# A change to a kernel

A Trainium2 kernel in raw Bass. Each change is traced through the code before it is run; then its result is given, and at the end why.

## The inputs

From the reference program:

~~~python
D_MODEL = 1024
BATCH = 1
SEQ = 256
DEPTH = 4
N_MIXERS = 3
BLOCK = 128
N_BUCKETS = 32
MAX_DISTANCE = 128
N_BIAS_CH = 16
DA_HEADS = 8
DA_QK_DIM = 64
DA_V_DIM = 2 * DA_QK_DIM
SB_HEADS = 16
SB_DIM = D_MODEL // SB_HEADS
SW_Q_HEADS = 16
SW_KV_HEADS = 4
SW_DIM = 64
SW_WINDOW = 128
D_FF = 2752
CONV_W = 3
EPS = 1e-6
NEG = -1e30
N_A = (DEPTH + 2) // 3
N_B = (DEPTH + 1) // 3
N_C = DEPTH // 3
DEPTH_2 = 1
D_MIX = D_MODEL
N_ATTN_HEADS = 8
ATTN_HEAD_DIM = 64
D_ATTN = N_ATTN_HEADS * ATTN_HEAD_DIM
D_POOL = D_MIX - D_ATTN
POOL_WINDOWS = (2, 4, 8, 16)
N_POOL_GROUPS = len(POOL_WINDOWS)
POOL_GROUP_DIM = D_POOL // N_POOL_GROUPS
D_IN = 3 * D_ATTN + D_POOL
MOBA_BLOCK = 256
MOBA_TOPK = 3
Q_CHUNK = 32
N_MEM = 256
XA_HEADS = 4
XA_HEAD_DIM = D_MODEL // XA_HEADS
D_FF_2 = 2816
MACARON_WEIGHT = 0.5
RMS_EPS = 1e-6
_drawn_inputs = setup_inputs
def setup_inputs(seed=0):
    out = dict(first_inputs(seed))
    for name, value in second_inputs(seed + 1).items():
        if name != "x":
            out[name + "_2"] = value
    return out
def setup_inputs(seed=0):
    import zlib
    import numpy as np
    out = dict(_drawn_inputs(seed))
    spreads = {}
    factors = {'sw_sinks': 4.658}
    for name, (base, spread) in spreads.items():
        noise = np.random.default_rng([zlib.crc32(name.encode()), seed]).standard_normal(out[name].shape)
        drawn = base * np.exp(spread * noise) if base else spread * noise
        out[name] = __import__('jax').numpy.asarray(drawn.astype(out[name].dtype))
    for name, factor in factors.items():
        out[name] = (out[name] * factor).astype(out[name].dtype)
    return out
~~~

## The kernel

This version passes the check below. Parts that the changes do not touch are left out, as marked.

~~~python
import math
from contextlib import ExitStack
import numpy as np
import concourse.bass as bass
from concourse import mybir
P = 128
T = 256
D = 1024
KC = D // P
QB = T // P
BW = 256
BE = KC * BW
RING = 3
DEPTH = 4
F1, F2 = 2752, 2816
NSTEP = 11
NLOOP, LSTEPS = 2, 4
PE_NLOOP, PE_LSTEPS = 3, 2
NCH = 2 * NSTEP
HD = 64
N_BUCKETS, MAX_DIST = 32, 128
NEG = -1e30
EPS = 1e-6
TW = 384
# ... lines 25 to 28 left out
G_ATTN, G_FFN, G_FINAL = 0, 4, 8
(G_FFN1_PRE, G_FFN1_POST, G_MIX_PRE, G_MIX_POST, G_XA_PRE, G_MEM, G_XA_POST, G_FFN2_PRE,
 G_FFN2_POST) = range(9, 18)
# ... lines 32 to 39 stand in the diff
    def prep(src, gain, a, r):
        out.append(dict(kind="prep", src=src, gain=gain, act=a, fill=c["fill"][a], stat=c["stat"], tree=c["tree"],
                        x=c["x"], r=r))
        c["fill"][a] += 1
        c["tree"] += 1
        c["stat"] += 1
        return c["stat"] - 1
    def lin(a, blocks, stat=None, r=0, r_of=None):
        c["roots"] += stat is not None
        out.append(dict(kind="lin", r_of=stat if r_of is None else r_of, act=a, fill=c["fill"][a] - 1, n=c["n"],
                        u=c["u"], blocks=blocks, stat=stat, r=r,
                        roots=c["roots"], x=c["x"], y=c["y"]))
        c["n"] += len(blocks)
        if blocks[0][0] == "proj":
            c["x"] += 4
        elif blocks[0][0] == "y":
            c["y"] += 4
        else:
            c["u"] += len(blocks)
    def attend(kind, a, heads, **kw):
        out.append(dict(kind=kind, act=a, fill=c["fill"][a], sg=c["sg"], kg=c["kg"], u=c["u"], heads=heads, y=c["y"],
                        stat=c["stat"], **kw))
        c["fill"][a] += 1
        if kind == "soft":
            c["sg"] += heads // 2
        if kw.get("diff") is not None:
            c["y"] += 8
# ... lines 67 to 73 stand in the diff
        c["u"] += NCH
        c["f"] += NCH
        c["hd"] += NSTEP
        c[dst] += 4
    def scale_x(src, gain, weight):
        bank = 4 if out[-1]["kind"] == "ffn" else 3
        out.append(dict(kind="post", bank=bank, src=src, gain=gain, weight=weight, stat=c["stat"], x=c["x"], y=c["y"],
                        added=c["added"]))
        c["added"] += 4 if src == "y" else 0
        c["stat"] += 1
# ... lines 84 to 124 left out
    for before, ph in zip(out, out[1:]):
# ... lines 126 to 128 left out
    for i, ph in enumerate(out):
# ... lines 130 to 134 left out
def model_kernel(nc, io, out):
    phases, total = plan()
    NBLOCKS = total["n"]
    rT_count = {n: i + 1 for i, n in enumerate(ph["n"] for ph in phases
                                               if ph["kind"] == "lin" and any(b[0] == "v" for b in ph["blocks"]))}
    ok_count = {sg: i + 1 for i, sg in enumerate(ph["sg"] for ph in phases if ph["kind"] == "soft" and not ph.get("cross"))}
    ok_count["cnt"] = 5
    tree_of = {ph["stat"]: ph["tree"] for ph in phases if ph["kind"] == "prep"}
    with ExitStack() as ctx:
        def sb(name, shape, dt=F32):
            return ctx.enter_context(nc.sbuf_tensor("sb_" + name, shape, dt))
        def sem(name):
            return ctx.enter_context(nc.semaphore(name))
        raw = sb("raw", [P, RING, BE])
        w_hi = sb("w_hi", [P, RING, BE], F32R)
        w_lo = sb("w_lo", [P, RING, BE], F32R)
# ... lines 151 to 158 left out
        bias = sb("bias", [P, 16, T])
# ... lines 160 to 175 left out
        hh = sb("hh", [P, 4, T], F32R)
        hl = sb("hl", [P, 4, T], F32R)
# ... lines 178 to 181 left out
        hid = work[:, 2560:3072].rearrange("p (c t) -> p c t", c=2)
# ... lines 183 to 187 left out
        memT = bias[:, 0:8, :]
# ... lines 189 to 194 left out
        sq = qT
# ... lines 196 to 198 left out
        inv_cnt = bias[:, 8:12, :]
        table_sb = v[0:16, 0, 0:TW]
# ... lines 201 to 207 stand in the diff
        s_first = sem("s_first")
        s_cin = sem("s_cin")
# ... lines 210 to 217 left out
        s_tab_out = sem("s_tab_out")
        s_bias_in = sem("s_bias_in")
        s_bias_ok = sem("s_bias_ok")
        s_lam = sem("s_lam")
        s_memT = sem("s_memT")
# ... lines 223 to 230 stand in the diff
        u_free = sem("u_free")
        x_ready = sem("x_ready")
        y_ready = sem("y_ready")
        y_scaled = sem("y_scaled")
# ... lines 235 to 241 stand in the diff
        r_ready = sem("r_ready")
        rT_done = sem("rT_done")
# ... lines 244 to 250 left out
        hh_ready = sem("hh_ready")
        hl_ready = sem("hl_ready")
        scores_ready = sem("scores_ready")
        biased = sem("biased")
# ... lines 255 to 287 left out
        s_out = sem("s_out")
        block = ctx.enter_context(nc.Block())
# ... lines 290 to 299 stand in the diff
            return ph["n"] + (2 * NSTEP + s0 if s0 >= NSTEP - 2 else 3 * s0 + 6)
        def turn_lag(ph):
# ... lines 302 to 306 left out
        def cols(ph, s0):
            return (ph["F"] - (NSTEP - 1) * 2 * P) // 2 if s0 == NSTEP - 1 else P
        def ffn_steps(eng, up, down):
            up(0, 0)
            up(1, 0)
            with eng.Fori(0, NLOOP) as i:
                for d in range(LSTEPS):
                    up(d + 2, LSTEPS * i)
                    down(d, LSTEPS * i)
            up(NSTEP - 1, 0)
            for s in range(NSTEP - 3, NSTEP):
                down(s, 0)
        @block.sync
        def _(sp):
            def load(a, s, dst, src):
                if a >= RING:
                    wait_block(sp, a - RING, s)
                sp.dma_start(dst, src).then_inc(raw_ready[a % RING], 16)
            def slot(a, k):
                return raw[:, a % RING, :].rearrange("p (k n) -> p k n", k=k)
            def small_loads():
                sp.wait_ge(s_rows, 2)
                sp.dma_start(gain_rows[4:8, :], io["ffn_norm"]).then_inc(s_gin, 16)
                sp.dma_start(gain_rows[8:9, :], io["final_norm"].unsqueeze(0)).then_inc(s_gin, 16)
# ... lines 331 to 345 left out
                sp.dma_start(sink[:, :], io["sw_sinks"].to_broadcast([P, 16])).then_inc(s_misc, 16)
                sp.dma_start(poolw[:, :, :], io["pool_w_2"][0].rearrange("g c d -> c g d")).then_inc(s_misc, 16)
            sp.dma_start(x_rows, io["x"][0].rearrange("(b p) d -> p b d", p=P)).then_inc(s_xin, 16)
            for ph in phases:
                if ph["kind"] == "lin":
                    for i, (_, (w, l), c0, _) in enumerate(ph["blocks"]):
                        if ph["n"] + i == RING:
                            small_loads()
                        src = io[w][l][:, c0:c0 + BW].rearrange("(k p) n -> p k n", p=P)
                        load(ph["n"] + i, 0, slot(ph["n"] + i, KC), src)
                elif ph["kind"] == "ffn":
                    def up(s0, s, ph=ph):
                        n = cols(ph, s0)
                        for part in range(2):
                            w, l, c0 = ph["up"][part]
                            b = up_block(ph, s0, part)
                            src = io[w][l][:, bass.ds(c0 + 2 * P * s0 + 2 * P * s, 2 * n)]
                            load(b, s, slot(b, KC)[:, :, 0:2 * n], src.rearrange("(k p) n -> p k n", p=P))
                    def down(s0, s, ph=ph):
                        n = cols(ph, s0)
                        w, l = ph["down"]
                        b = down_block(ph, s0)
                        src = io[w][l][bass.ds(2 * P * s0 + 2 * P * s, 2 * n), :]
                        load(b, s, slot(b, 2)[0:n, :, :], src.rearrange("(k p) n -> p k n", p=n))
                    ffn_steps(sp, up, down)
                elif ph.get("moba"):
                    moba_lo = 8 * (ph["fill"] + 1)
                elif ph.get("src") == "mem":
# ... lines 374 to 376 left out
            sp.dma_start(out[0].rearrange("(b p) d -> p b d", p=P), x_rows).then_inc(s_out, 16)
            sp.wait_ge(s_out, 16)
# ... lines 379 to 391 stand in the diff
                ins = pool.tensor_scalar(inv_cnt[:, g, :], dist, float(2 << g), None, ALU.min)
            ins.then_inc(s_bias_ok, 1)
        @block.gpsimd
        def _(pool):
            links = [0]
            def link(ins):
# ... lines 398 to 411 stand in the diff
            link(pool.memset(ident[:, :], 0.0))
            pool.affine_select(out=ident[:, :], in_=ident[:, :], compare_op=ALU.not_equal, fill=1.0, base=0,
                               pattern=[[-1, P]], channel_multiplier=1).then_inc(s_const, 1)
            pool.memset(ones[:, :], 1.0).then_inc(s_const, 1)
            link(pool.memset(upper[:, :], 1.0))
            pool.affine_select(out=upper[:, :], in_=upper[:, :], compare_op=ALU.is_ge, fill=0.0, base=0,
                               pattern=[[-1, P]], channel_multiplier=1).then_inc(s_const, 1)
            link(pool.memset(one_col[:, :], 0.0))
# ... lines 420 to 463 stand in the diff
                    if ph["n"] == 0:
                        pool.wait_ge(s_bias_in, 16)
                        mask_bias()
                elif kind == "soft":
                    for g in range(ph["heads"] // 2):
                        pool.wait_ge(rs_ready, ph["sg"] + g + 1)
                        if g >= 2:
                            pool.wait_ge(pt_done, ph["sg"] + g - 1)
# ... lines 472 to 475 left out
                elif kind == "stick":
                    for half in range(2):
# ... lines 478 to 481 left out
                        for g in range(4):
                            pool.wait_ge(a_exp, ph["kg"] + 4 * half + g + 1)
# ... lines 484 to 517 stand in the diff
            if warmed[0]:
                act.wait_ge(warm_done, warmed[0])
            warmed[0] += 1
            act.activation(warm_out[:, :], ones[:, 0:1], func).then_inc(warm_done, 1)
        def softmax_act(act, ph):
            G = ph["heads"] // 2
# ... lines 524 to 527 left out
            if ph["sg"] == 0:
# ... lines 529 to 532 left out
            def exps(g):
                sg = ph["sg"] + g
                act.wait_ge(negmax, sg + 1)
# ... lines 536 to 543 left out
            def copy_pt(g):
                sg = ph["sg"] + g
                act.wait_ge(pt_done, sg + 1)
                if g >= 2:
                    act.wait_ge(pv_done, sg - 1)
# ... lines 549 to 552 left out
            def out_hi(g):
                sg = ph["sg"] + g
                act.wait_ge(pv_done, sg + 1)
                if ph.get("diff") is not None:
                    act.activation(y[:, g, :], UB[2 + g % 2][:, 0:T], ACT.Copy).then_inc(y_ready, 1)
                    act.activation(sq[:, g, :], UB[2 + g % 2][:, 0:T], ACT.Square).then_inc(sub_sq, 1)
# ... lines 559 to 587 left out
        def stick_act(act, ph):
            a = ph["act"]
            for half in range(2):
# ... lines 591 to 603 left out
                for g in range(4):
                    t = tbuf[:, 2 * g:2 * g + 2, :]
                    act.wait_ge(t_exp, k0 + g + 1)
                    act.activation(t, t, ACT.Ln, bias=1.0).then_inc(t_ln, 1)
# ... lines 608 to 616 left out
        def _(act):
            act.dma_start(first_rows, io["attn_norm"]).then_inc(s_first, 16)
            def split(a, s=0):
                if a >= NBLOCKS:
                    return
                act.wait_ge(raw_ready[a % RING], 16 * (a // RING + 1) + 16 * s)
                if a >= RING:
                    act.wait_ge(blocks_done, a - RING + 1 + RING * s)
                act.activation(w_hi[:, a % RING, :], raw[:, a % RING, :], ACT.Copy).then_inc(hi_ready, 1)
            def root(si, bank=3, mul=1.0):
                act.wait_ge(ss_done, si + 1)
                if si >= 1:
                    act.wait_ge(r_ready, si)
# ... lines 630 to 636 left out
            def square_pair(src, i):
                act.activation(sq[:, 2 * i:2 * i + 2, :], src[:, 2 * i:2 * i + 2, :], ACT.Square).then_inc(sq_ready, 1)
            def prep_pair(ph, i):
                act.wait_ge(x_ready, ph["x"] - 4 + i + 1)
# ... lines 641 to 648 left out
            for ph in phases[1:]:
                kind = ph["kind"]
# ... lines 651 to 654 left out
                elif kind == "post":
                    warm(act, ACT.Sqrt)
                    for i in range(4):
# ... lines 658 to 660 left out
                        else:
                            act.wait_ge(x_ready, ph["x"] - 4 + i + 1)
# ... lines 663 to 683 left out
                elif kind == "ffn":
                    def up(s0, s, ph=ph):
                        b = up_block(ph, s0, 0)
                        if s0 == 0 and "ahead" not in ph:
                            split(b + 2)
                        split(b + 3, s)
                        if s0 == 0:
                            root(ph["stat"])
                        n = cols(ph, s0)
                        def newest_tap(c):
                            if ph["conv"] is None:
                                return
                            u = ph["u"] + 2 * s0 + c
                            f = ph["f"] + 2 * s0 + c
                            act.wait_ge(u_free, u + 1 + 2 * s)
                            if f >= 2:
                                act.wait_ge(hid_ready, f - 1 + 2 * s)
                            for h in range(2):
                                at = (2 * s0 + c) * 32
                                rw, rb = (ph["conv"] * 3 + 2) * 2 + h, 24 + ph["conv"] * 2 + h
                                act.activation(acc[0:n, c, h, :], us[0:n, c, h, :], ACT.Identity,
                                               scale=cw[0:n, bass.ds(at + rw + 64 * s, 1)],
                                               bias=cw[0:n, bass.ds(at + rb + 64 * s, 1)]).then_inc(conv_acc, 1)
                        newest_tap(0)
                        split(b + 4, s)
                        newest_tap(1)
                        for c in range(2):
                            f = ph["f"] + 2 * s0 + c
                            if ph["conv"] is not None:
                                act.wait_ge(conv_t0, 2 * f + 1 + 4 * s)
                                src = acc[0:n, c, 0, :]
                            else:
                                act.wait_ge(u_free, ph["u"] + 2 * s0 + c + 1 + 2 * s)
                                act.wait_ge(hid_ready, f - 1 + 2 * s)
                                src = us[0:n, c, 0, :]
                            act.activation(sil[0:n, c, :], src, ACT.Silu).then_inc(sil_ready, 1)
                        for c in range(2):
                            if c == 0 and s0 >= 2:
                                act.wait_ge(blocks_done, down_block(ph, s0 - 2) + 1 + 3 * s)
                            act.wait_ge(hid_ready, ph["f"] + 2 * s0 + c + 1 + 2 * s)
                            act.activation(hh[0:n, 2 * (s0 % 2) + c, :], hid[0:n, c, :], ACT.Copy).then_inc(hh_ready, 1)
                    def down(s0, s, ph=ph):
                        if s0 < NSTEP - 1:
                            split(down_block(ph, s0) + 3, s)
# ... lines 728 to 732 left out
        def _(pe):
# ... lines 734 to 740 left out
            def square_total(si):
                pe.wait_ge(sq_sum, tree_of[si] + 1)
                if si >= 1:
                    pe.wait_ge(sd_ready, si)
                pe.matmul(DB[3][:, 0:T], ones[:, :], sq[:, 0, :], start=True, stop=True, skip_group_check=True)\
                    .then_inc(ss_done, 1)
            def square_total_by_chunk(ph):
                pe.wait_ge(sd_ready, ph["stat"])
                for c in range(KC):
                    pe.wait_ge(sq_ready, 4 * ph["stat"] + c // 2 + 1)
# ... lines 751 to 753 left out
            def linear(ph):
# ... lines 755 to 757 left out
                for i, (typ, _, _, _) in enumerate(ph["blocks"]):
# ... lines 759 to 763 left out
                    elif i == 0:
                        pe.wait_ge(act_lo[a], 8 * (ph["fill"] + 1))
# ... lines 766 to 792 left out
            def ffn(ph):
                a = ph["act"]
                def up(s0, s):
                    n = cols(ph, s0)
                    for part in range(2):
                        b = up_block(ph, s0, part)
                        wait_block(pe, b, s)
                        wh, wl = weights(b, KC)
                        first_block = s0 == 0 and part == 0
                        order = ([(c, k) for k in range(KC) for c in range(2)] if first_block
                                 else [(c, k) for c in range(2) for k in range(KC)])
                        for c, k in order:
                            u = ph["u"] + 2 * s0 + c
                            if part == 0 and k == 0:
                                pe.wait_ge(u_free, u - 3 + 2 * s)
                            if first_block and (c, k) == (1, 0):
                                pe.wait_ge(x_ready, ph["x"] - 2)
                            if first_block and c == 0:
                                pe.wait_ge(act_hi[a], 8 * ph["fill"] + k + 1)
                                pe.wait_ge(act_lo[a], 8 * ph["fill"] + k + 1)
                            cs = slice(c * n, c * n + P)
                            ins = product(UB[u % 4][:, part * T:(part + 1) * T], wh[:, k, cs], wl[:, k, cs],
                                          a_hi[a][:, k, :], a_lo[a][:, k, :], k == 0 and part == 0, k == KC - 1)
                            if part == 1 and (c, k) == (0, KC - 1):
                                ins.then_inc(half_done, 1)
                        ins.then_inc(blocks_done, 1)
                        if s0 == 0 and part == 1:
                            square_total(ph["stat"])
                def down(s0, s):
                    n = cols(ph, s0)
                    b = down_block(ph, s0)
                    wait_block(pe, b, s)
                    wh, wl = weights(b, 2)
                    last = s0 == NSTEP - 1
                    order = ([(k, m) for i in range(4) for k in range(2) for m in (2 * i, 2 * i + 1)] if last
                             else [(k, m) for k in range(2) for m in range(KC)])
                    for k, m in order:
                        at = 2 * (s0 % 2) + k
                        if m == 0:
                            pe.wait_ge(hl_ready, ph["f"] + 2 * s0 + k + 1 + 2 * s)
                        first = first_down and s0 == 0 and k == 0 and m % 2 == 0
                        ins = product(DB[m // 2][:, (m % 2) * T:(m % 2 + 1) * T], wh[0:n, k, m * P:(m + 1) * P],
                                      wl[0:n, k, m * P:(m + 1) * P], hh[0:n, at, :], hl[0:n, at, :], first,
                                      last and k == 1)
                        if last and k == 1 and m in (1, 3, 5):
                            ins.then_inc(bank_done, 1)
                    ins.then_inc(blocks_done, 1)
# ... lines 840 to 859 left out
            def softmax(ph):
# ... lines 861 to 863 left out
                def scores(g):
                    if g == 0:
                        pe.wait_ge(u_free, ph["u"])
                    if g >= 2:
                        pe.wait_ge(biased, ph["sg"] + g - 1)
# ... lines 869 to 883 left out
                def turn(g):
                    pe.wait_ge(diag_ready, ph["sg"] + g + 1)
                    if g >= 1:
                        pe.wait_ge(pt_ready, ph["sg"] + g)
# ... lines 888 to 894 left out
                def values(g):
                    pe.wait_ge(pt_ready, ph["sg"] + g + 1)
# ... lines 897 to 899 left out
                    elif cross:
                        if g >= 1:
                            pe.wait_ge(act_lo[a], 8 * ph["fill"] + 4 * g)
                    elif g >= 2:
                        pe.wait_ge(act_lo[a], 8 * ph["fill"] + g - 1)
# ... lines 905 to 942 left out
                if ph.get("moba"):
                    pe.wait_ge(win_ok, 4)
                    pe.wait_ge(s_misc, 48)
                    pe.wait_ge(biased, ph["sg"] + G)
                    for g in range(4):
                        src = (win_a, win_b)[g % 2][:, g, :]
# ... lines 949 to 951 left out
            def stick(ph):
                a = ph["act"]
                for half in range(2):
# ... lines 955 to 984 left out
                    def values(g):
                        pe.wait_ge(a_ready, k0 + g + 1)
                        if half:
                            pe.wait_ge(act_lo[a], 8 * ph["fill"] + g + 1)
# ... lines 989 to 1016 left out
            def setup_rest():
                pe.wait_ge(s_tab_in, 32)
                pe.wait_ge(x_ready, 4)
# ... lines 1020 to 1024 left out
                for j in range(NCH):
                    at = j * P if j < NCH - 1 else (NCH - 2) * P + last
# ... lines 1027 to 1029 left out
                for c in range(KC):
                    at = NSTEP * 32 + (c % 4) * NG
# ... lines 1032 to 1053 left out
            pe.wait_ge(x_ready, total["x"])
            for c in range(KC):
                for q in range(QB):
                    at = q * D + c * P
                    ins = pe.transpose(DB[at // 512][:, at % 512:at % 512 + P], x[:, c, q * P:(q + 1) * P], ident[:, :])
            ins.then_inc(s_outT, 1)
        @block.vector
        def _(dve):
            links = [0]
            def link(ins):
                links[0] += 1
# ... lines 1065 to 1074 stand in the diff
                dve.wait_ge(r_ready, si + 1)
            def pairs(ap):
                return ap.rearrange("p (c t) -> p c t", c=2)
            def linear(ph):
                def take(i):
                    typ, _, _, j = ph["blocks"][i]
                    b, u = ph["n"] + i, ph["u"] + i
                    if typ == "v" and ("v" not in (t[0] for t in ph["blocks"][:i])):
                        if ph["n"] == 0:
                            dve.wait_ge(s_tab_out, 16)
# ... lines 1085 to 1093 left out
                    elif typ == "kdup":
                        for g in range(4):
                            for h in range(2):
                                ins = dve.tensor_tensor(kT[h * HD:(h + 1) * HD, g, :],
# ... lines 1098 to 1105 left out
                    elif typ == "proj":
                        xs = x[:, 2 * j:2 * j + 2, :]
                        dve.tensor_tensor(xs, pairs(o), xs, ALU.add).then_inc(x_ready, 1)
                    elif typ == "y":
                        dve.tensor_copy(y[:, 2 * j:2 * j + 2, :], pairs(o)).then_inc(y_ready, 1)
                for i in range(len(ph["blocks"])):
# ... lines 1112 to 1125 left out
                    if ph["blocks"][0][0] == "pool" and 2 <= i < 7:
# ... lines 1127 to 1129 left out
            def lo_pair(ph, src, i):
                a = ph["act"]
                for c in (2 * i, 2 * i + 1):
                    dve.wait_ge(act_hi[a], 8 * ph["fill"] + c + 1)
                    dve.scalar_tensor_tensor(out=a_lo[a][:, c, :], in0=src[:, c, :],
# ... lines 1135 to 1140 stand in the diff
                        dve.wait_ge(s_memT, i + 1)
# ... lines 1142 to 1147 stand in the diff
                    if i and "then" in ph:
                        lo_pair(ph["then"], x, i - 1)
                if "then" in ph:
                    lo_pair(ph["then"], x, 3)
            def post(ph):
                if "ahead" in ph:
                    split(ph["ahead"])
                invert(ph["stat"], 0)
                r = r_all[:, 0, :]
                def finish(i):
                    for c in (2 * i, 2 * i + 1):
                        g = gains[:, c, ph["gain"]:ph["gain"] + 1]
                        dst = x if ph["src"] == "x" else y
                        ins = dve.scalar_tensor_tensor(out=dst[:, c, :], in0=dst[:, c, :], scalar=g, in1=r, op0=ALU.mult,
                                                       op1=ALU.mult)
                    ins.then_inc(y_scaled if ph["src"] == "y" else x_ready, 1)
                chunk_pairs(ph, finish)
            def ffn(ph):
                def up(s0, s):
                    b = up_block(ph, s0, 0)
                    if s0 == 0 and "ahead" not in ph:
                        split(b + 2)
                    split(b + 3, s)
                    if s0 == 0:
                        invert(ph["stat"], 0)
                    n = cols(ph, s0)
                    def take(c):
                        f, u = ph["f"] + 2 * s0 + c, ph["u"] + 2 * s0 + c
                        if c == 0:
                            dve.wait_ge(half_done, ph["hd"] + s0 + 1 + s)
                        else:
                            dve.wait_ge(blocks_done, b + 2 + 3 * s)
                        if f >= 2:
                            dve.wait_ge(hid_ready, f - 1 + 2 * s)
                        dve.tensor_tensor(us[0:n, c, :, :], pairs(UB[u % 4])[0:n], both(r_all[0:n, 0, :]), ALU.mult)\
                            .then_inc(u_free, 1)
                    def older_taps(c):
                        if ph["conv"] is None:
                            return
                        f = ph["f"] + 2 * s0 + c
                        at = (2 * s0 + c) * 32
                        for tap, done in ((1, conv_t1), (0, conv_t0)):
                            sh = 2 - tap
                            for h in range(2):
                                dve.wait_ge(conv_acc if tap else conv_t1, 2 * f + h + 1 + 4 * s)
                                rw = (ph["conv"] * 3 + tap) * 2 + h
                                dve.scalar_tensor_tensor(
                                    out=acc[0:n, c, h, sh:T], in0=us[0:n, c, h, 0:T - sh],
# ... lines 1196 to 1201 stand in the diff
                    older_taps(1)
                    for c in range(2):
                        f = ph["f"] + 2 * s0 + c
                        if ph["conv"] is not None:
                            dve.wait_ge(conv_t0, 2 * f + 2 + 4 * s)
                        dve.wait_ge(sil_ready, f + 1 + 2 * s)
                        if f >= 2:
# ... lines 1209 to 1217 stand in the diff
                        dve.wait_ge(bank_done, 3 * ph["index"] + i + 1)
                    else:
                        dve.wait_ge(blocks_done, ph["n"] + 3 * NSTEP)
                    if ph["dst"] == "x":
# ... lines 1222 to 1227 stand in the diff
                G = ph["heads"] // 2
                a = ph["act"]
# ... lines 1230 to 1232 left out
                def maxima(g):
                    sg = ph["sg"] + g
                    dve.wait_ge(scores_ready, sg + 1)
                    if g >= 4:
                        dve.wait_ge(pt_done, sg - 3)
                    S = PS[:, 2 * (g % 2):2 * (g % 2) + 2, 0:W]
                    p = prob_of(ph, g)
# ... lines 1240 to 1246 stand in the diff
                                                 in1=tab, op0=ALU.mult, op1=ALU.add).then_inc(biased, 1)
                    dve.wait_ge(biased, sg + 1)
                    small = sm_small[:, g % 2]
                    dve.tensor_reduce(small[:, 0, 0:2], p[:, :, 0:A], AX_X, ALU.max)
                    link(dve.tensor_reduce(small[:, 0, 2:4], p[:, :, A:W], AX_X, ALU.max))
                    if ph.get("sink"):
                        sk = both(sink[:, 2 * g:2 * g + 2])
                        mx = small[:, 0, :].rearrange("p (a b) -> p a b", a=2)
                        link(dve.tensor_tensor(mx, mx, sk, ALU.max))
                        dve.tensor_tensor(small[:, 4, :].rearrange("p (a b) -> p a b", a=2), sk, mx, ALU.subtract)
                    dve.tensor_scalar(small[:, 1, :], small[:, 0, :], -1.0, None, ALU.mult).then_inc(negmax, 1)
                def sums(g):
                    sg = ph["sg"] + g
                    dve.wait_ge(exp_ready, sg + 1)
                    if g >= 2:
                        dve.wait_ge(diag_ready, sg - 1)
# ... lines 1263 to 1271 left out
                def out_lo(g):
                    if cross:
                        for i in range(4):
                            c = 4 * g + i
                            dve.wait_ge(act_hi[a], 8 * ph["fill"] + c - c % 2 + 2)
                            dve.tensor_tensor(a_lo[a][:, c, :], UB[2 + i // 2][:, (i % 2) * T:(i % 2 + 1) * T],
                                              a_hi[a][:, c, :].bitcast(F32), ALU.subtract).then_inc(act_lo[a], 1)
                    elif ph.get("diff") is None:
                        dve.wait_ge(act_hi[a], 8 * ph["fill"] + g + 1)
                        dve.tensor_tensor(a_lo[a][:, g, :], UB[2 + g % 2][:, 0:T], a_hi[a][:, g, :].bitcast(F32),
                                          ALU.subtract).then_inc(act_lo[a], 1)
                if ph["sg"] == 0:
                    lambdas()
                if not cross:
                    dve.wait_ge(s_bias_ok, ok_count[ph["sg"]])
# ... lines 1287 to 1294 left out
                if ph.get("diff") is not None:
# ... lines 1296 to 1298 left out
                    def head_lo(i):
                        c = slice(2 * i, 2 * i + 2)
                        dve.wait_ge(act_hi[a], 8 * ph["fill"] + 2 * i + 2)
# ... lines 1302 to 1315 left out
                if moba:
                    for g in range(4):
                        dve.wait_ge(act_hi[a], 8 * ph["fill"] + 4 + 2 * (g // 2) + 2)
# ... lines 1319 to 1322 left out
            def window_step(i):
                if i == 0:
                    dve.wait_ge(s_bias_ok, ok_count["cnt"])
                    link(dve.reciprocal(inv_cnt, inv_cnt))
                if i < 4:
                    src, dst, sh = (pin if i == 0 else (win_b, win_a)[i % 2]), (win_a, win_b)[i % 2], 1 << i
# ... lines 1329 to 1332 left out
                for g in range(4):
                    w = (win_a, win_b)[g % 2][:, g, :]
                    link(dve.tensor_tensor(w, w, inv_cnt[:, g, :], ALU.mult))
                    dve.tensor_tensor(w, w, pin[:, g, :], ALU.subtract).then_inc(win_ok, 1)
            def stick(ph):
                a = ph["act"]
                for half in range(2):
# ... lines 1340 to 1357 left out
                    for g in range(4):
                        c = 4 * half + g
                        dve.wait_ge(act_hi[a], 8 * ph["fill"] + c + 1)
                        dve.tensor_tensor(a_lo[a][:, c, :], UB[g][:, 0:T], a_hi[a][:, c, :].bitcast(F32), ALU.subtract)\
                            .then_inc(act_lo[a], 1)
            def setup_rest():
                dve.wait_ge(s_setup_pe, 6)
                dve.tensor_copy(table_sb, DB[0][0:16, 0:TW]).then_inc(s_tab, 1)
                dve.wait_ge(s_setup_pe, 7)
                dve.tensor_copy(cw[:, :].rearrange("p (a b) -> p a b", a=2), PS[:, 1:3, 0:NSTEP * 32]).then_inc(s_conv, 1)
# ... lines 1368 to 1373 left out
                dve.tensor_reduce(lam_s[:, :].rearrange("p (a b) -> p a b", a=2), prod, AX_X, ALU.add).then_inc(s_lam, 1)
            def lambdas():
# ... lines 1376 to 1379 left out
                for j, l in enumerate((0, 3)):
                    e = lam_s[:, 2 * j:2 * j + 2]
                    link(dve.tensor_tensor(lam_fac[:, j, 1:2], e[:, 1:2], e[:, 0:1], ALU.subtract))
                    for c in (3, 1):
                        link(dve.tensor_scalar(lam_fac[:, j, c:c + 1], lam_fac[:, j, 1:2], -lambda_init(l), None, ALU.add))
# ... lines 1385 to 1391 left out
            for i in range(4):
                dve.wait_ge(s_setup_pe, i + 2)
                dve.tensor_copy(x[:, 2 * i:2 * i + 2, :], pairs(DB[i])).then_inc(x_ready, 1)
            dve.wait_ge(s_gain, 1)
            split(0)
# ... lines 1397 to 1403 stand in the diff
                dve.tensor_copy(x_rows.rearrange("p b d -> p (b d)")[:, i * 512:(i + 1) * 512], DB[i]).then_inc(s_outc, 1)
_INS = ["x", "rel_bias", "attn_norm", "ffn_norm", "w_o", "da_w_qkv", "da_lambda", "da_subln", "sb_w_qkv", "sw_w_qkv",
        "sw_sinks", "ffn_w_up", "ffn_conv_w", "ffn_conv_b", "ffn_w_down", "final_norm", "mem_2", "ffn1_pre_g_2",
        "ffn1_w_gate_2", "ffn1_w_up_2", "ffn1_w_down_2", "ffn1_post_g_2", "mix_pre_g_2", "w_in_2", "pool_w_2",
# ... lines 1408 to 1414 stand in the diff
    bucket = np.where(dist < half, dist, np.minimum(large, N_BUCKETS - 1))
    return (np.arange(N_BUCKETS)[:, None] == bucket[None, :]).astype(np.float32)
def kernel(**inputs):
# ... lines 1418 to 1421 left out
    for name in _INS + ["bucket_of_distance"]:
        a = bucket_of_distance() if name == "bucket_of_distance" else np.ascontiguousarray(inputs[name])
        arrays[f"in_{name}"] = a
        io[name] = nc.dram_tensor(f"in_{name}", a.shape, mybir.dt.from_np(a.dtype), kind="ExternalInput").ap()
    out = nc.dram_tensor("out_0", (1, T, D), F32, kind="ExternalOutput").ap()
# ... lines 1427 to 1429 left out
~~~

## The check

Each version is built for the chip and then run in the instruction-level simulator with its race detector on. The run must end, and the outputs must be finite and agree with the reference within bounds. A version can fail by a data race, a semaphore race, a deadlock, NaN or inf, wrong values, a read of memory that it has not written, or a refusal by the build. The simulator fills memory that was never written with NaN and refuses most reads of bytes that still belong to an earlier tile.

## Change 1, to the kernel above

~~~diff
--- before.py
+++ after.py
@@ -32,8 +32,6 @@
 G_POOL, G_SUBLN, NG = 18, 19, 21
 def lambda_init(layer):
     return 0.8 - 0.6 * math.exp(-0.3 * layer)
-def dve_splits(n):
-    return 2 * (n // RING) + min(n % RING, 1) + 1
 def plan():
     c = dict(n=0, u=0, f=0, stat=0, tree=0, roots=0, added=0, x=4, y=0, hd=0, sg=0, fill=[0, 0], kg=0)
     out = []
@@ -67,7 +65,7 @@
         if kind == "stick":
             c["kg"] += heads // 2
     def ffn(F, a, wup, wdown, conv, dst, stat):
-        out.append(dict(kind="ffn", index=c["hd"] // NSTEP, F=F, act=a, fill=c["fill"][a] - 1, n=c["n"], u=c["u"], f=c["f"], hd=c["hd"],
+        out.append(dict(kind="ffn", bias_used=c["sg"], index=c["hd"] // NSTEP, F=F, act=a, fill=c["fill"][a] - 1, n=c["n"], u=c["u"], f=c["f"], hd=c["hd"],
                         up=wup, down=wdown, conv=conv, dst=dst, stat=stat, x=c["x"], y=c["y"]))
         c["roots"] += 1
         c["n"] += 3 * NSTEP
@@ -201,7 +199,7 @@
         PS = ctx.enter_context(nc.psum_tensor("ps", [P, 8, 512], F32))
         DB = [PS[:, i, :] for i in range(4)]
         UB = [PS[:, 4 + i, :] for i in range(4)]
-        bias_dram = nc.dram_tensor("bias_dram", [16, P * TW], F32)
+        bias_dram = nc.dram_tensor("bias_dram", [16, TW], F32)
         s_const = sem("s_const")
         s_xin = sem("s_xin")
         s_gin = sem("s_gin")
@@ -223,8 +221,7 @@
         s_mem_ok = sem("s_mem_ok")
         raw_ready = [sem(f"raw_ready{i}") for i in range(RING)]
         hi_ready = sem("hi_ready")
-        lo_dve = sem("lo_dve")
-        lo_pool = sem("lo_pool")
+        lo_ready = sem("lo_ready")
         blocks_done = sem("blocks_done")
         half_done = sem("half_done")
         bank_done = sem("bank_done")
@@ -235,7 +232,6 @@
         act_hi = [sem(f"act_hi{i}") for i in range(2)]
         act_lo = [sem(f"act_lo{i}") for i in range(2)]
         sq_ready = sem("sq_ready")
-        sq_tree = sem("sq_tree")
         sq_sum = sem("sq_sum")
         ss_done = sem("ss_done")
         sd_ready = sem("sd_ready")
@@ -290,10 +286,7 @@
         def both(ap, n=2):
             return ap.unsqueeze(1).to_broadcast([ap.shape[0], n, ap.shape[1]])
         def wait_block(eng, a, s=0):
-            if a % RING == 2:
-                eng.wait_ge(lo_pool, a // RING + 1 + s)
-            else:
-                eng.wait_ge(lo_dve, dve_splits(a) + 2 * s)
+            eng.wait_ge(lo_ready, a + 1 + RING * s)
         def up_block(ph, s0, part):
             return ph["n"] + part + (2 * s0 if s0 < 2 else 3 * s0 - 2)
         def down_block(ph, s0):
@@ -379,13 +372,13 @@
         def make_alibi(pool, link):
             dist = y[:, 0, :]
             idx = y[:, 1, :].bitcast(mybir.dt.int32)
-            link(pool.iota(idx, pattern=[[-1, T]], base=P, channel_multiplier=1))
+            link(pool.iota(idx, pattern=[[1, T]], base=1 - P, channel_multiplier=1))
             link(pool.tensor_copy(dist, idx))
             for h in range(8):
                 ins = pool.tensor_scalar(bias[:, h, :], dist, -2.0 ** -(h + 1), None, ALU.mult)
             link(ins)
-            pool.affine_select(out=bias[:, 0:8, P:T], in_=bias[:, 0:8, P:T], compare_op=ALU.is_ge, fill=NEG, base=0,
-                               pattern=[[0, 8], [-1, P]], channel_multiplier=1).then_inc(s_bias_ok, 1)
+            pool.affine_select(out=bias[:, 0:8, 0:P], in_=bias[:, 0:8, 0:P], compare_op=ALU.is_ge, fill=NEG, base=1 - P,
+                               pattern=[[0, 8], [1, P]], channel_multiplier=1).then_inc(s_bias_ok, 1)
             link(pool.iota(idx, pattern=[[1, T]], base=1, channel_multiplier=0))
             link(pool.tensor_copy(dist, idx))
             for g in range(4):
@@ -398,14 +391,6 @@
                 links[0] += 1
                 ins.then_inc(pool_link, 1)
                 pool.wait_ge(pool_link, links[0])
-            def split(a, s=0):
-                if a % RING == 2 and a < NBLOCKS:
-                    pool.wait_ge(hi_ready, a + 1 + RING * s)
-                    pool.tensor_tensor(w_lo[:, 2, :], raw[:, 2, :], w_hi[:, 2, :].bitcast(F32), ALU.subtract)\
-                        .then_inc(lo_pool, 1)
-            def causal(ap, heads, op, fill):
-                return pool.affine_select(out=ap, in_=ap, compare_op=op, fill=fill, base=0,
-                                          pattern=[[0, heads], [-1, P]], channel_multiplier=1)
             def anticausal(ap, heads):
                 return pool.affine_select(out=ap, in_=ap, compare_op=ALU.is_gt, fill=0.0, base=0,
                                           pattern=[[0, heads], [1, P]], channel_multiplier=-1)
@@ -420,44 +405,25 @@
             pool.memset(one_col[:, 7:8], 1.0)
             pool.memset(lam_fac[:, :, :], 1.0).then_inc(s_const, 1)
             def mask_bias():
-                causal(bias[:, :, P:T], 16, ALU.is_ge, NEG).then_inc(s_bias_ok, 1)
-            def square_sum(ph):
-                si, k = ph["stat"], ph["tree"]
-                for i in range(4):
-                    pool.wait_ge(sq_ready, 4 * si + i + 1)
-                    if i >= 2:
-                        pool.wait_ge(sq_tree, 3 * k + i - 1)
-                    if i:
-                        pool.tensor_tensor(sq[:, 0:2, :], sq[:, 0:2, :], sq[:, 2 * i:2 * i + 2, :], ALU.add)\
-                            .then_inc(sq_tree, 1)
-                pool.wait_ge(sq_tree, 3 * k + 3)
-                pool.tensor_tensor(sq[:, 0, :], sq[:, 0, :], sq[:, 1, :], ALU.add).then_inc(sq_sum, 1)
+                pool.affine_select(out=bias[:, :, 0:P], in_=bias[:, :, 0:P], compare_op=ALU.is_ge, fill=NEG, base=1 - P,
+                                   pattern=[[0, 16], [1, P]], channel_multiplier=1).then_inc(s_bias_ok, 1)
             def load_bias():
-                src = bass.AP(bias_dram, 127, [[TW - 1, P], [P * TW, 16], [1, T]])
+                src = bass.AP(bias_dram, 0, [[1, P], [TW, 16], [1, T]])
                 pool.dma_start(bias[:, :, :], src).then_inc(s_bias_in, 16)
             for ph in phases:
                 kind = ph["kind"]
                 if kind == "post":
-                    if "ahead" in ph:
-                        split(ph["ahead"])
                     if ph["src"] == "y":
                         for i in range(4):
                             c = slice(2 * i, 2 * i + 2)
                             pool.wait_ge(y_scaled, ph["added"] + i + 1)
                             pool.tensor_tensor(x[:, c, :], x[:, c, :], y[:, c, :], ALU.add).then_inc(x_ready, 1)
-                elif kind == "prep":
-                    square_sum(ph)
                 elif kind == "lin":
                     for i in range(len(ph["blocks"])):
                         b = ph["n"] + i
-                        if i == 0 and "ahead" not in ph:
-                            split(b + 2)
-                        if i < len(ph["blocks"]) - 1:
-                            split(b + 3)
                         if b == 3:
                             pool.wait_ge(s_tab, 1)
-                            pool.dma_start(bias_dram[:, :].rearrange("h (q z) -> h q z", q=P),
-                                           table_sb.unsqueeze(1).to_broadcast([16, P, TW])).then_inc(s_tab_out, 16)
+                            pool.dma_start(bias_dram[:, :], table_sb).then_inc(s_tab_out, 16)
                         if b == 6:
                             pool.wait_ge(s_tab_out, 16)
                             load_bias()
@@ -484,34 +450,19 @@
                             anticausal(zbuf[:, 2 * g:2 * g + 2, 0:P], 2)
                             anticausal(zbuf[:, 2 * g:2 * g + 2, 2 * P:3 * P], 2).then_inc(a_ready, 1)
                 elif kind == "ffn":
-                    def hidden(s0, s, ph=ph):
-                        n = cols(ph, s0)
-                        for c in range(2):
-                            f = ph["f"] + 2 * s0 + c
-                            at = 2 * (s0 % 2) + c
-                            pool.wait_ge(hh_ready, f + 1 + 2 * s)
-                            pool.tensor_tensor(hl[0:n, at, :], hid[0:n, c, :], hh[0:n, at, :].bitcast(F32),
-                                               ALU.subtract).then_inc(hl_ready, 1)
-                    def up(s0, s, ph=ph):
-                        b = up_block(ph, s0, 0)
-                        if s0 == 0 and "ahead" not in ph:
-                            split(b + 2)
-                        split(b + 3, s)
-                        split(b + 4, s)
-                        hidden(s0, s)
-                    def down(s0, s, ph=ph):
-                        if s0 < NSTEP - 1:
-                            split(down_block(ph, s0) + 3, s)
-                    ffn_steps(pool, up, down)
                     if ph["conv"] == 1:
-                        pool.affine_select(out=bias[:, :, 0:P], in_=bias[:, :, 0:P], compare_op=ALU.is_gt, fill=NEG,
-                                           base=0, pattern=[[0, 16], [1, P]], channel_multiplier=-1)\
+                        pool.wait_ge(biased, ph["bias_used"])
+                        pool.affine_select(out=bias[:, :, P:T], in_=bias[:, :, P:T], compare_op=ALU.is_gt, fill=NEG,
+                                           base=P - 1, pattern=[[0, 16], [-1, P]], channel_multiplier=-1)\
                             .then_inc(s_bias_ok, 1)
                     if ph["conv"] == 2:
+                        pool.wait_ge(biased, ph["bias_used"])
                         load_bias()
                         pool.wait_ge(s_bias_in, 32)
                         mask_bias()
                     if ph["conv"] == 3:
+                        pool.wait_ge(biased, ph["bias_used"])
+                        pool.wait_ge(x_ready, ph["x"] + 4)
                         make_alibi(pool, link)
         warmed = [0]
         def warm(act, func):
@@ -1065,10 +1016,10 @@
                 ins.then_inc(dve_link, 1)
                 dve.wait_ge(dve_link, links[0])
             def split(a, s=0):
-                if a % RING != 2 and a < NBLOCKS:
+                if a < NBLOCKS:
                     dve.wait_ge(hi_ready, a + 1 + RING * s)
                     dve.tensor_tensor(w_lo[:, a % RING, :], raw[:, a % RING, :], w_hi[:, a % RING, :].bitcast(F32),
-                                      ALU.subtract).then_inc(lo_dve, 1)
+                                      ALU.subtract).then_inc(lo_ready, 1)
             def invert(si, r):
                 dve.wait_ge(sd_ready, si + 1)
                 dve.reciprocal(r_all[:, r, :], sd[:, :]).then_inc(r_ready, 1)
@@ -1135,6 +1086,11 @@
                                              scalar=gains[:, c, ph["gain"]:ph["gain"] + 1],
                                              in1=a_hi[a][:, c, :].bitcast(F32), op0=ALU.mult, op1=ALU.subtract)\
                         .then_inc(act_lo[a], 1)
+            def square_sum(ph):
+                dve.wait_ge(sq_ready, 4 * ph["stat"] + 4)
+                link(dve.tensor_tensor(sq[:, 0:4, :], sq[:, 0:4, :], sq[:, 4:8, :], ALU.add))
+                link(dve.tensor_tensor(sq[:, 0:2, :], sq[:, 0:2, :], sq[:, 2:4, :], ALU.add))
+                dve.tensor_tensor(sq[:, 0, :], sq[:, 0, :], sq[:, 1, :], ALU.add).then_inc(sq_sum, 1)
             def prep(ph):
                 if ph["src"] == "mem":
                     for i in range(4):
@@ -1142,6 +1098,7 @@
                         dve.tensor_copy(memT[:, 2 * i:2 * i + 2, :], pairs(DB[i])).then_inc(s_mem_ok, 1)
                     for i in range(4):
                         lo_pair(ph, memT, i)
+                square_sum(ph)
             def chunk_pairs(ph, finish):
                 for i in range(4):
                     finish(i)
@@ -1196,6 +1153,8 @@
                                     scalar=cw[0:n, bass.ds(at + rw + 64 * s, 1)], in1=acc[0:n, c, h, sh:T],
                                     op0=ALU.mult, op1=ALU.add).then_inc(done, 1)
                     take(0)
+                    if s0:
+                        hidden_lo(s0 - 1, s)
                     older_taps(0)
                     take(1)
                     split(b + 4, s)
@@ -1209,9 +1168,18 @@
                             dve.wait_ge(hl_ready, f - 1 + 2 * s)
                         val = acc[0:n, c, 1, :] if ph["conv"] is not None else us[0:n, c, 1, :]
                         dve.tensor_tensor(hid[0:n, c, :], sil[0:n, c, :], val, ALU.mult).then_inc(hid_ready, 1)
+                def hidden_lo(s0, s):
+                    n = cols(ph, s0)
+                    for c in range(2):
+                        at = 2 * (s0 % 2) + c
+                        dve.wait_ge(hh_ready, ph["f"] + 2 * s0 + c + 1 + 2 * s)
+                        dve.tensor_tensor(hl[0:n, at, :], hid[0:n, c, :], hh[0:n, at, :].bitcast(F32), ALU.subtract)\
+                            .then_inc(hl_ready, 1)
                 def down(s0, s):
                     if s0 < NSTEP - 1:
                         split(down_block(ph, s0) + 3, s)
+                    if s0 == NSTEP - 3:
+                        hidden_lo(NSTEP - 1, 0)
                 ffn_steps(dve, up, down)
                 def finish(i):
                     if i < 3:
@@ -1222,6 +1190,8 @@
                         xs = x[:, 2 * i:2 * i + 2, :]
                         dve.tensor_tensor(xs, pairs(DB[i]), xs, ALU.add).then_inc(x_ready, 1)
                     else:
+                        if i == 0:
+                            dve.wait_ge(s_bias_ok, ok_count["cnt"])
                         dve.tensor_copy(y[:, 2 * i:2 * i + 2, :], pairs(DB[i])).then_inc(y_ready, 1)
                 chunk_pairs(ph, finish)
             def softmax(ph):
@@ -1240,7 +1210,7 @@
                     if cross:
                         dve.tensor_scalar(p, S, ph["scale"], None, ALU.mult).then_inc(biased, 1)
                     else:
-                        tab = bias[:, 2 * g:2 * g + 2, :]
+                        tab = bias[:, 2 * g:2 * g + 2, ::-1]
                         dve.scalar_tensor_tensor(out=p[:, :, 0:P], in0=S[:, :, 0:P], scalar=ph["scale"],
                                                  in1=tab[:, :, P:T], op0=ALU.mult, op1=ALU.add)
                         dve.scalar_tensor_tensor(out=p[:, :, P:W], in0=S[:, :, P:W], scalar=ph["scale"],
@@ -1397,7 +1367,8 @@
             for i in range(4):
                 lo_pair(phases[0], x, i)
             split(1)
-            for ph in phases:
+            square_sum(phases[0])
+            for ph in phases[1:]:
                 {"prep": prep, "post": post, "lin": linear, "ffn": ffn, "soft": softmax, "stick": stick}[ph["kind"]](ph)
             for i in range(4):
                 dve.wait_ge(s_outT, 1)
@@ -1408,7 +1379,7 @@
         "pool_scale_2", "w_out_2", "mix_post_g_2", "xa_pre_g_2", "mem_g_2", "xa_wq_2", "xa_wkv_2", "xa_wo_2",
         "xa_post_g_2", "ffn2_pre_g_2", "ffn2_w_gate_2", "ffn2_w_up_2", "ffn2_w_down_2", "ffn2_post_g_2"]
 def bucket_of_distance():
-    dist = np.maximum(T - 1 - np.arange(TW), 0)
+    dist = np.maximum(np.arange(TW) - (P - 1), 0)
     half = N_BUCKETS // 2
     large = half + (np.log(np.maximum(dist, 1).astype(np.float32) / half) / math.log(MAX_DIST / half)
                     * (N_BUCKETS - half)).astype(np.int32)
~~~

### Trace

1. Diff, in order.
- `dve_splits` goes; `ffn` phases gain `bias_used=c["sg"]`.
- `bias_dram` shrinks from [16, 128*384] to [16, 384].
- `lo_dve`/`lo_pool` become `lo_ready`; `sq_tree` goes; `wait_block` waits `a + 1 + RING * s`.
- `make_alibi`, `mask_bias`, the window mask and `load_bias` change index direction; the table is stored once per head.
- Pool loses `split`, `square_sum` and `hidden`; its ffn branches gain waits on `biased` and, for conv 3, `x_ready`.
- DVE `split` takes every block; DVE gains `square_sum` and `hidden_lo`, and waits for `s_bias_ok` before writing `y`.
- `tab` becomes `bias[..., ::-1]`; the DVE loop starts at `phases[1:]`; `bucket_of_distance` is re-indexed.

2. Bias values. Old: source offset 127, partition step 383, so z = 127 + t - p and dist = 255 - z = 128 + p - t. New: element p + u with dist = p + u - 127; the reversed read has u = 255 - t, giving 128 + p - t again. The largest index is 127 + 255 = 382, inside 384. The first score block reads reversed columns 128..255 (u = 127..0), giving p - j for key j. Equal values.

3. Masks. Causal: `base=1 - P`, pattern +1, multiplier +1 on u = 0..127 keeps p + u - 127 >= 0, which is dist >= 0; u >= 128 always has dist >= 1. Window: for u = 128 + j, the kept test is 127 - j - p > 0; dist = p + j + 1 < 128 is the same test. Alibi: iota gives u + p - 127, times the slope; its mask matches the causal one. `inv_cnt` is built from the unreversed 1..256 iota and multiplied unreversed. These agree.

4. Is the reversed operand legal on DVE? It is a free-dimension step of -1 with dim 0 untouched. The Trainium skill's VectorE performance-mode page names step ±1 as a normal pattern, and fp32 is element-aligned. Whether the builder's slicing takes `::-1` and then `P:T` is not printed; no printed rule refuses it.

5. Table round trip. The `bias_dram` write has 16 rows of 384 from `table_sb`, both 2-D. `load_bias` follows `pool.wait_ge(s_tab_out, 16)`, and DVE waits the same semaphore before writing `v`. `mask_bias` follows `s_bias_in` 16. The removed Pool split(8) used to hold back the first load through `hi_ready` 9. Whether some setup staging buffer shares the bias bytes lies in lines left out; the printed aliases `memT` and `inv_cnt` are used only later.

6. Split order on DVE. ffn up(0), b = n: blocks n+2, n+3, n+4. up(1), b = n+2: n+5, n+6. up(2), b = n+4: n+7, n+8; down(0), block n+6: n+9. up(3), b = n+7: n+10, n+11. At the end, down(8) (n+30) splits n+33 and down(9) (n+31) splits n+34; the next phase begins at its b+2 = n+35. Each block appears once and in order, so `lo_ready` = a + 1 means block a. In the loop, s = 4 moves the block by 12, keeping a % 3, and the wait adds 3*4 = 12. The slot's old PE read is finished because ACT waited `blocks_done, a - RING + 1` before `hi_ready`. Sync reloads raw only after `lo_ready`, and so after both reads. The DVE `linear` splits are left out; Pool's removed pattern was b+2 at the start, then b+3.

7. Can `hidden_lo` deadlock? At up(1): take(0) waits half_done of step 1; PE reaches it with no hl. Then hidden_lo(0) waits hh of step 0, which ACT writes from hid of step 0, already made. At up(5): hidden_lo(4) needs ACT hh of step 4, which waits down(2); down(2) needs hl of step 2, made at up(3), and PE runs down(2) before up(5). At up(10): hh of step 9 waits down(7), whose hl came at up(8). After it, down(8) on DVE waits split n+33, whose ACT part needs `blocks_done` n+31, so PE's down(8), needing hl of step 8, made at up(9). hidden_lo(10) follows; PE's down(9) has hl from up(10), and down(10) then gets its own. No cycle forms.

8. `hidden_lo` bytes and counts. At trip i = 1, d = 2, s = 4: up(4, 4) is real step 8 and hidden_lo(3, 4) is step 7; slot 2*(3%2)+c equals 2*(7%2)+c, and the wait is f + 6 + c + 1 + 8 = f + 2*7 + c + 1. Overwriting hid waits `hl_ready, f - 1 + 2s`, now incremented before it on DVE itself. Overwriting hl waits hh, which waited for the down two steps back. The final call uses `cols(ph, 10)`, the partial height where F is `F1`. The next ffn's first hid write finds all 22 earlier increments. `hidden_lo` is bound before `ffn_steps` runs it.

9. `square_sum`. It waits `4 * stat + 4`, then sums 8 to 4 to 2 to 1 chunks with `link` between the dependent adds, a completion wait that the same-engine read-after-write needs. `sq_sum` rises once per prep, matching `tree_of[si] + 1`. Phase 0 gets the explicit call and is then skipped, so none is counted twice. Does DVE block something ACT needs for the squares? ACT's squares need x, and DVE has already issued it, or the `y_scaled` that Pool's add into x waits for; for mem, `s_mem_ok` and the lo pairs come first. PE waits for `sq_sum` inside the following linear or ffn, which DVE enters only afterwards. The exact ACT lines for prep are partly left out.

10. Pool running ahead. Without `hidden`, what holds back the bias rewrites? conv 1 waits `biased >= bias_used`, every score group issued so far; the window mask then gives `s_bias_ok` 2. conv 2 waits the count that includes the layer-2 groups, whose DVE side had waited `s_bias_ok` 2, so the reload follows the earlier Pool write too; it gives 3. The `s_bias_in` wait of 32 counts two DMAs separated by a full wait for 16. conv 3 waits `biased` and `x_ready, ph["x"] + 4`; `x` is recorded before the increment, so this is the end of that ffn, after the old y readers. Alibi gives 4 and the counts give 5 = `ok_count["cnt"]`.

11. Alibi scratch in `y[:, 0:2]`. Next printed writer: the macaron ffn's `tensor_copy(y...)`, formerly protected through Pool's hl work. `dve.wait_ge(s_bias_ok, ok_count["cnt"])` at i == 0 now protects it, and Pool needs nothing from that ffn to finish. `memT` and window reads come later on DVE, behind the same value. An alias of y with ffn scratch would matter, but its declaration is left out.

12. Weighing. The riskiest new access is Pool's alibi scratch in y while DVE is free to advance; the `s_bias_ok` 5 wait closes it against the y writer. Remaining doubt: unseen aliases, ACT prep lines and builder slicing. No printed line leads to a failure, so the forecast is that the version passes.

Verdict before the run: it passes the check (chance of passing: 83 in 100).

### Result

The version passed the check. It also gave the right result on a Trainium2 chip.

## Why change 1 passed

A near version failed with a data race:

~~~text
RaceCondition: Single-core race (core 0)
WRITE(sb_y) without proper synchronization with prior op READ(sb_y) which is Pool instruction #164, but this WRITE is only synchronized with Pool instructions through #147.
Prior Instruction I-1270 :  PL TensorScalarPtr out=[dt.float32@sb_bias_set+2816:[[4096, 128], [1, 256]]] in=[dt.float32@sb_y_set:[[2048, 128], [1, 256]], 16] op0=AluOpType.min reverse0=False op1=AluOpType.bypass reverse1=False apply_transpose=False is_tensor_scalar_addr=False is_scalar_tensor_tensor=False is_tensor_tensor_scan=False negate_second_output=False  update:S[s_bias_ok]++1
[cut]
~~~

From that version to this one:

~~~diff
--- before.py
+++ after.py
@@ -1191,4 +1191,6 @@
                         dve.tensor_tensor(xs, pairs(DB[i]), xs, ALU.add).then_inc(x_ready, 1)
                     else:
+                        if i == 0:
+                            dve.wait_ge(s_bias_ok, ok_count["cnt"])
                         dve.tensor_copy(y[:, 2 * i:2 * i + 2, :], pairs(DB[i])).then_inc(y_ready, 1)
                 chunk_pairs(ph, finish)
~~~

The riskiest place is Pool's scratch. `make_alibi` puts `dist` in `y[:, 0, :]`, and its last loop reads it into `inv_cnt`. DVE later overwrites `y` at the end of an ffn with `dst` y.

In the earlier kernel, Pool's `hidden` for that later ffn stood after `make_alibi` in Pool's program. PE's `down` needed its `hl_ready`, and DVE's `y` write waited on `bank_done` or `blocks_done`. The change moves that work to DVE as `hidden_lo`, so this chain no longer passes through Pool.

The line that restores the order is `dve.wait_ge(s_bias_ok, ok_count["cnt"])` at `i == 0`. The mask, window, reload, alibi and count steps give `s_bias_ok` 1, 2, 3, 4 and 5, and 5 comes from the last `tensor_scalar` reading `dist`.

The near version lacks only this wait. Its message names Pool #164, a `min` reading `sb_y` with `update:S[s_bias_ok]++1`, against a write ordered with Pool only through #147. The writing instruction is not printed; it is likely the `tensor_copy` into `y`. The deciding rule, that an overwrite must be ordered after the earlier read, comes from the message; the Trainium skill's overview says engines synchronize only through semaphores.

The trace in hindsight. The forecast was right. Step 11 decided it: it found the alibi scratch in `y`, the lost protection through Pool's `hl` work, and the new wait for 5. The recounts hold: splits up to n+34, `hidden_lo` at f + 14 + c + 1, and `s_bias_ok` 1 to 5. Steps 4, 5, 6, 9 and 11 left doubts on unseen lines: the `::-1` slice, staging aliases, the splits in DVE `linear`, ACT's prep lines and what shares `y`. The build settles the slice, and the simulator pass with the correct chip result shows that none of the others broke these runs.

To carry over. When work moves off an engine that also uses a buffer as scratch, check whether that work's semaphore was what ordered the scratch read before the next writer, and find the wait that replaces it.
